# A change to a kernel

A Trainium2 kernel in raw Bass for eight cores. Each change is traced through the code before it is run; then its result is given, and at the end why.

## The inputs

From the reference program:

~~~python
D_MODEL = 1024
BATCH = 8
SEQ = 2048
DEPTH = 1
RET_HEADS = 4
RET_DK = 64
RET_DV = 128
RET_CHUNK = 128
RET_ROPE_BASE = 10000.0
SWA_HEADS = 8
SWA_KV_HEADS = 2
SWA_HEAD_DIM = 64
SWA_GROUP = SWA_HEADS // SWA_KV_HEADS
WINDOW = 128
SWA_BLOCK = WINDOW
NUM_BUCKETS = 32
MAX_DISTANCE = 128
RET_QK = RET_HEADS * RET_DK
RET_V = RET_HEADS * RET_DV
SWA_Q = SWA_HEADS * SWA_HEAD_DIM
SWA_KV = SWA_KV_HEADS * SWA_HEAD_DIM
D_MIX = RET_V + SWA_Q
SPLIT_SIZES = (RET_QK, RET_QK, RET_V, RET_V, SWA_Q, SWA_KV, SWA_KV, SWA_Q)
D_IN = sum(SPLIT_SIZES)
NORM_EPS = 1e-6
GN_EPS = 1e-5
NEG_INF = -1e30
def setup_inputs(seed: int = 0) -> dict:
    key = jax.random.key(seed)
    ks = jax.random.split(key, 9)
    f32 = jnp.float32
    x = jax.random.normal(ks[0], (BATCH, SEQ, D_MODEL), f32)
    norm_w = 1.0 + 0.02 * jax.random.normal(ks[1], (D_MODEL,), f32)
    w_in = jax.random.normal(ks[2], (D_MODEL, D_IN), f32) * D_MODEL ** -0.5
    ret_norm_w = 1.0 + 0.02 * jax.random.normal(ks[3], (RET_V,), f32)
    q_norm_w = 1.0 + 0.02 * jax.random.normal(ks[4], (SWA_HEAD_DIM,), f32)
    k_norm_w = 1.0 + 0.02 * jax.random.normal(ks[5], (SWA_HEAD_DIM,), f32)
    sinks = 0.5 * jax.random.normal(ks[6], (SWA_HEADS,), f32)
    rel_bias = 0.1 * jax.random.normal(ks[7], (NUM_BUCKETS, SWA_HEADS), f32)
    w_out = jax.random.normal(ks[8], (D_MIX, D_MODEL), f32) * D_MIX ** -0.5
    return {"x": x, "norm_w": norm_w, "w_in": w_in, "ret_norm_w": ret_norm_w,
            "q_norm_w": q_norm_w, "k_norm_w": k_norm_w, "sinks": sinks,
            "rel_bias": rel_bias, "w_out": w_out}
~~~

## The kernel

This version passes the check below. Parts that the changes do not touch are left out, as marked.

~~~python
import math
from contextlib import ExitStack
import numpy as np
import concourse.bass as bass
import concourse.mybir as mybir
from concourse.bass_utils import run_bass_kernel_spmd
F32 = mybir.dt.float32
BF16 = mybir.dt.bfloat16
AF = mybir.ActivationFunctionType
ALU = mybir.AluOpType
AX = mybir.AxisListType
D_MODEL = 1024
SEQ = 2048
NT = SEQ // 128
D_IN = 2816
N_CORES = 8
NORM_EPS = 1e-6
GN_EPS = 1e-5
C_QK, C_V, C_RG, C_SQ, C_SKV, C_SG = 0, 512, 1024, 1536, 2048, 2304
LEAD = 4
# ... lines 21 to 42 stand in the diff
    nf = np.maximum(n, 1).astype(np.float32)
    large = max_exact + (np.log(nf / np.float32(max_exact)) / np.float32(math.log(128 / max_exact))
                         * np.float32(32 - max_exact)).astype(np.int32)
    large = np.minimum(large, 31)
    return np.where(n < max_exact, n, large)
def _consts():
    c = {}
    c["ident"] = np.eye(128, dtype=np.float32)
    jj = np.arange(128)[:, None]
    ii = np.arange(128)[None, :]
    c["maskc"] = (ii >= jj).astype(np.float32)
    bk = _t5_bucket_np((127 - np.arange(256)) % 128)
    oh = np.zeros((32, 256), np.float32)
    oh[bk, np.arange(256)] = 1.0
    c["oh"] = np.tile(oh, (3, 1))
    half = 32
    inv_freq = 10000.0 ** (-np.arange(half, dtype=np.float64) / half)
    pos = np.arange(SEQ, dtype=np.float64)
    ang = pos[:, None] * inv_freq[None, :]
    h = np.arange(4, dtype=np.float64)
    gamma = 1.0 - np.exp2(-5.0 - h)
    s = np.concatenate([gamma[None, :] ** (pos[:, None] - SEQ // 2),
                        gamma[None, :] ** (SEQ // 2 - pos[:, None]) * (64.0 ** -0.5)], axis=1)
    rope = np.stack([np.cos(ang)[:, None, :] * s[:, :, None], np.sin(ang)[:, None, :] * s[:, :, None]], axis=1)
    c["rope"] = rope.reshape(SEQ, 512).astype(np.float32)
# ... lines 68 to 70 left out
def build_nc():
    nc = bass.Bass("TRN2", target_bir_lowering=False)
    def din(name, shape):
        return nc.dram_tensor(name, list(shape), F32, kind="ExternalInput").ap()
    x_d = din("x", [SEQ, D_MODEL])
    win_d = din("w_in", [D_MODEL, D_IN])
    wout_d = din("w_out", [D_MODEL, D_MODEL])
# ... lines 78 to 83 stand in the diff
            return es.enter_context(nc.sbuf_tensor("s_" + name, list(shape), dt))
        def sem(name):
            return es.enter_context(nc.semaphore(name))
        def sems(text):
            return [sem(name) for name in text.split()]
        w_in_bf = sb("w_in_bf", [128, 8, D_IN], BF16)
        w_out_bf = sb("w_out_bf", [128, 8, D_MODEL], BF16)
        par = sb("par", [128, P_N])
# ... lines 92 to 94 left out
        mtmp = sb("mtmp", [128, 8])
        eps6 = sb("eps6", [128, 1])
        eps5 = sb("eps5", [128, 1])
        oh_bf = sb("oh_bf", [96, 256], BF16)
        rb3 = sb("rb3", [96, 8], BF16)
# ... lines 100 to 106 stand in the diff
        ss = [sb(f"ss{i}", [128, 4]) for i in range(2)]
        xn = [sb(f"xn{i}", [128, D_MODEL], BF16) for i in range(2)]
        xT = [sb(f"xT{i}", [128, 8, 128], BF16) for i in range(NXT)]
        t1 = sb("t1", [128, 512])
        t2 = sb("t2", [128, 512])
        qkr = [sb(f"qkr{i}", [128, 512], BF16) for i in range(5)]
        qkT = [sb(f"qkT{i}", [128, 4, 128], BF16) for i in range(5)]
        vb = [sb(f"vb{i}", [128, 512], BF16) for i in range(5)]
        gates = sb("gates", [128, 1024])
# ... lines 116 to 124 left out
        ys = sb("ys", [128, 1024])
        mixed = sb("mixed", [128, D_MODEL], BF16)
        Pff = sb("Pff", [128, 1024])
        Pbf = [sb(f"Pbf{i}", [128, 512], BF16) for i in range(4)]
        den = [sb(f"den{i}", [128, 16]) for i in range(2)]
        mT = [sb(f"mT{i}", [128, 8, 128], BF16) for i in range(2)]
        gate_r, gate_s = gates[:, 0:512], gates[:, 512:1024]
        ybuf, gs2 = ys[:, 0:512], ys[:, 512:1024]
        Pf = [Pff[:, 0:512], Pff[:, 512:1024]]
        bank = [es.enter_context(nc.psum_tensor(f"p_b{i}", [128, 512], F32)) for i in range(8)]
# ... lines 135 to 141 stand in the diff
        P_QK = [bank[0], bank[1], bank[2], bank[7]]
        P_V = [bank[5], bank[6], bank[0], bank[1]]
        P_SQ = [bank[2], bank[5], bank[6], bank[7]]
        P_SKV = [bank[0], bank[1], bank[4], bank[3]]
        B_E = [bank[5], bank[6]]
# ... lines 147 to 152 left out
            return P_V[f] if f < LEAD else B_V
        def b_sq(f):
            return P_SQ[f] if f < LEAD else B_SQ
        def b_skv(f):
            return P_SKV[f] if f < LEAD else B_SKV
# ... lines 158 to 169 stand in the diff
        (a_sum, a_ln, a_rs, a_vb, a_sqq, a_sqk, a_vx, a_lnq, a_rq, a_qkT, a_gr, a_gs, a_qnT, a_p, a_lng, a_gn,
         a_e, a_es) = sems(
# ... lines 172 to 182 stand in the diff
            return tile[:, :].rearrange("p (h f d) -> p h f d", h=8, f=2)
        def wait_xT(engine, t):
            if t <= LEAD:
                engine.wait_ge(v_xT, 2 * t + 2)
            else:
                engine.wait_ge(d_xT[t % 2], 16 * ((t - LEAD - 1) // 2 + 1))
        def wait_qkT(engine, t):
            if t < LEAD:
                engine.wait_ge(a_qkT, t + 1)
            else:
                engine.wait_ge(d_qkT[t % 2], 16 * ((t - LEAD) // 2 + 1))
        def wait_qnT(engine, t):
            if t < LEAD:
# ... lines 196 to 218 stand in the diff
            def load_rot(t):
# ... lines 220 to 246 stand in the diff
            def turn_qn(f):
                sp.wait_ge(v_qn, f + 1)
                sp.wait_ge(v_kn, 2 * f + 2)
                if f > LEAD + 1:
                    sp.wait_ge(p_s, n_scores(f - LEAD))
                sp.dma_start_transpose(out=qknT[f % 6][:, :, :], in_=qkn[f % 2][:, :]).then_inc(d_qnT[f % 2], 16)
            def turn_ret(t):
                sp.wait_ge(g_mr, t + 1)
                if t > 1:
                    sp.wait_ge(p_o, 2 * t - 2)
                sp.dma_start_transpose(out=mT[t % 2][:, 0:4, :], in_=mixed[:, 0:512]).then_inc(d_mTr, 16)
            def turn_swa(t):
                sp.wait_ge(v_ms, 2 * t + 2)
                if t > 1:
                    sp.wait_ge(p_o, 2 * t - 2)
                sp.dma_start_transpose(out=mT[t % 2][:, 4:8, :], in_=mixed[:, 512:1024]).then_inc(d_mTs, 16)
# ... lines 263 to 290 stand in the diff
                    turn_swa(t - 1)
                if t + 7 < NT:
                    load_x(t + 7)
                if t + 6 < NT:
# ... lines 295 to 304 stand in the diff
                if f < NT:
                    turn_qn(f)
                if t > 0:
                    store(t - 1, 1)
            turn_swa(NT - 1)
            store(NT - 1, 0)
            store(NT - 1, 1)
            for i in range(2 * NXR):
# ... lines 313 to 319 stand in the diff
                    pe.wait_ge(v_kn, 2)
                    pe.wait_ge(a_vx, 1)
                for c in range(8):
                    ins = pe.transpose(T_X[t][:, c * 128:(c + 1) * 128], xn[t % 2][:, c * 128:(c + 1) * 128], ident[:, :])
                ins.then_inc(p_x, 1)
            def project(t, out, c0, n, done):
# ... lines 326 to 338 stand in the diff
            def proj_qk(f):
                if f > LEAD:
                    pe.wait_ge(v_qn, f)
                project(f, b_qk(f), C_QK, 512, p_qk)
            def proj_v(f):
                if f < 2:
                    pe.wait_ge(a_e, 2)
                if f == 2 or f == 3:
                    pe.wait_ge(v_rot, f - 1)
# ... lines 348 to 353 left out
                project(f, b_v(f), C_V, 512, p_v)
            def proj_sq(f):
                if f == 0:
                    pe.wait_ge(v_rot, 3)
                if f == 1 or f == 2:
                    pe.wait_ge(a_vb, f)
                if f == 3:
                    pe.wait_ge(v_rot, 4)
                if f >= LEAD:
                    pe.wait_ge(v_rot, f + 1)
                project(f, b_sq(f), C_SQ, 512, p_sq)
            def proj_skv(f):
# ... lines 366 to 373 left out
                project(f, b_skv(f), C_SKV, 256, p_skv)
            def proj_rg(t):
# ... lines 376 to 379 left out
                project(t, B_RG, C_RG, 512, p_rg)
            def proj_sg(t):
                if t == 0:
                    pe.wait_ge(v_kn, 2 * LEAD)
                    pe.wait_ge(a_vx, LEAD)
                if t > 0:
# ... lines 386 to 392 stand in the diff
                    pe.wait_ge(a_qkT, f - 1)
                for p in range(4):
                    ins = pe.transpose(T_QK[f][:, p * 128:(p + 1) * 128], qkr[f % 5][:, p * 128:(p + 1) * 128], ident[:, :])
                ins.then_inc(p_tqk, 1)
            def transpose_qn(f):
# ... lines 398 to 407 left out
            def scores_cur(t):
# ... lines 409 to 415 left out
                if t > 1:
                    pe.wait_ge(v_ot, 2 * t - 2)
                for g in range(2):
                    score(t, 0, g, B_SC[g])
            def scores_prev(t):
                pe.wait_ge(v_ms, 2 * t)
# ... lines 422 to 432 left out
            def ret_state(t):
# ... lines 434 to 438 left out
                for p in range(2):
                    ins = pe.matmul(B_KV[:, p * 256:(p + 1) * 256], qkr[t % 5][:, 256 + p * 128:256 + (p + 1) * 128],
# ... lines 441 to 455 left out
            def attend(t):
                pe.wait_ge(g_p, n_scores(t + 1))
                if t + 1 < NT:
                    pe.wait_ge(v_T, 2 * t + 2)
                for g in range(2):
                    if g == 1 and t == 0:
                        pe.wait_ge(a_qnT, LEAD)
                    if g == 1 and t > 0:
                        pe.wait_ge(v_ot, 2 * t - 1)
# ... lines 465 to 472 left out
            def out_proj(t, hf):
                if hf == 0 and t + 1 < NT:
                    pe.wait_ge(a_p, n_scores(t + 2))
                if hf == 0 and t + 1 == NT:
                    pe.wait_ge(v_ms, 2 * NT)
                if hf == 1 and t + 1 < NT:
                    pe.wait_ge(v_sT, 2 * t + 4)
# ... lines 480 to 491 stand in the diff
                        pe.wait_ge(d_mTs, 16 * (t + 1))
                    ins = pe.matmul(B_O[hf][:, :], mT[t % 2][:, c, :], w_out_bf[:, c, hf * 512:(hf + 1) * 512],
                                    start=c == 0, stop=c == 7)
                ins.then_inc(p_o, 1)
            pe.wait_ge(v_oh, 1)
            pe.wait_ge(v_rb, 2)
            for i in range(128):
                ins = pe.matmul(B_E[i // 64][:, (i % 64) * 8:(i % 64 + 1) * 8], oh_bf[:, 127 - i:255 - i], rb3[:, :],
                                start=True, stop=True)
                if i % 64 == 63:
                    ins.then_inc(p_e, 1)
# ... lines 503 to 513 stand in the diff
                transpose_qk(f)
            for f in range(LEAD):
                proj_sq(f)
            for f in range(LEAD):
                proj_skv(f)
# ... lines 519 to 550 left out
        def act_program(act):
            def norm_stat(t):
                act.wait_ge(dx[t % NXS], 16 * (t // NXS + 1))
                if 1 < t < LEAD + 3:
                    act.wait_ge(p_x, t - 1)
                if t >= LEAD + 3:
                    wait_xT(act, t - 2)
                act.activation(xn[t % 2][:, :], xs[t % NXS][:, :], AF.Square,
                               accum_out=ss[t % 2][:, 0:1]).then_inc(a_sum, 1)
                act.wait_ge(a_sum, t + 1)
                if t == 0:
                    act.wait_ge(v_set, 2)
                act.activation(ss[t % 2][:, 1:2], ss[t % 2][:, 0:1], AF.Ln, bias=eps6[:, 0:1],
                               scale=1.0 / D_MODEL).then_inc(a_ln, 1)
                act.wait_ge(a_ln, t + 1)
                act.activation(ss[t % 2][:, 2:3], ss[t % 2][:, 1:2], AF.Exp, scale=-0.5).then_inc(a_rs, 1)
            def bias_exp(half):
                act.wait_ge(p_e, half + 1)
                act.wait_ge(v_mt, 7)
                act.activation(EBp[:, :, half * 64:(half + 1) * 64].rearrange("p h i -> p i h"),
                               B_E[half][:, :].rearrange("p (i h) -> p i h", h=8), AF.Exp,
                               bias=mtmp[:, 5:6], scale=1.0).then_inc(a_e, 1)
# ... lines 573 to 587 left out
            def copy_sv(f):
                if f == 0:
                    act.wait_ge(g_set, 8)
# ... lines 591 to 594 left out
            def qk_norm(f):
                act.wait_ge(v_redq, f + 1)
                act.wait_ge(v_redk, f + 1)
                act.activation(ssq[f % 5][:, 10:20], ssq[f % 5][:, 0:10], AF.Ln, bias=eps6[:, 0:1],
                               scale=1.0 / 64).then_inc(a_lnq, 1)
# ... lines 600 to 602 left out
                act.activation(ssq[f % 5][:, 20:30], ssq[f % 5][:, 10:20], AF.Exp, scale=-0.5).then_inc(a_rq, 1)
# ... lines 604 to 611 left out
            def gate_ret(t):
                act.wait_ge(p_rg, t + 1)
                if t > 0:
                    act.wait_ge(g_mr, t)
                act.activation(gate_r, B_RG[:, :], AF.Silu).then_inc(a_gr, 1)
            def gate_swa(t):
                act.wait_ge(p_sg, t + 1)
                if t > 0:
                    act.wait_ge(g_gs, 2 * t)
                act.activation(gate_s, B_SG[:, :], AF.Silu).then_inc(a_gs, 1)
            def exps(t, which):
                for g in range(2):
                    n = n_scores(t) + 2 * which + g
                    act.wait_ge(p_s, n + 1)
                    if n > 1:
                        act.wait_ge(g_p, n - 1)
                    act.activation(Pf[n % 2], (B_SP if which else B_SC)[g][:, :], AF.Exp, bias=mtmp[:, 6:7],
                                   scale=1.0).then_inc(a_p, 1)
            def gn_norm(t):
                act.wait_ge(v_ag, t + 1)
                b = bmv[t % 2]
                act.activation(b[:, 8:12], b[:, 0:8].rearrange("p (h s) -> p h s", s=2)[:, :, 1], AF.Ln,
                               bias=eps5[:, 0:1], scale=1.0).then_inc(a_lng, 1)
# ... lines 635 to 637 left out
                act.activation(b[:, 12:16], b[:, 8:12], AF.Exp, scale=-0.5).then_inc(a_gn, 1)
            norm_stat(0)
            norm_stat(1)
            act.wait_ge(v_mt, 7)
            act.activation(esink[:, :], par[:, P_SK:P_SK + 8], AF.Exp, bias=mtmp[:, 4:5], scale=1.0).then_inc(a_es, 1)
            bias_exp(0)
            bias_exp(1)
            norm_stat(2)
            norm_stat(3)
            for f in range(LEAD):
                copy_v(f)
                copy_qkT(f)
            for f in range(LEAD):
                square_q(f)
            norm_stat(4)
            square_k(0)
            copy_sv(0)
            for f in range(LEAD):
                qk_norm(f)
                if f + 1 < LEAD:
                    square_k(f + 1)
                    copy_sv(f + 1)
                if f > 0:
# ... lines 661 to 666 stand in the diff
                if f < NT:
# ... lines 668 to 675 stand in the diff
                    copy_sv(f)
                gn_norm(t)
                if f < NT:
                    qk_norm(f)
# ... lines 680 to 691 stand in the diff
                    dve.tensor_copy(xT[t][:, hf * 4:(hf + 1) * 4, :],
                                    T_X[t][:, hf * 512:(hf + 1) * 512].rearrange("p (c t) -> p c t", c=4)).then_inc(v_xT, 1)
            def rotate(f):
# ... lines 695 to 703 stand in the diff
                    dve.wait_ge(a_lnq, f - 4)
                dve.tensor_reduce(ssq[f % 5][:, 8:10], sqj[:, 512:640].rearrange("p (h d) -> p h d", h=2), AX.X,
                                  ALU.add).then_inc(v_redk, 1)
            def sum_q(f):
                dve.wait_ge(a_sqq, f + 1)
                if f > 4:
                    dve.wait_ge(a_lnq, f - 4)
                dve.tensor_reduce(ssq[f % 5][:, 0:8], sqj[:, 0:512].rearrange("p (h d) -> p h d", h=8), AX.X,
                                  ALU.add).then_inc(v_redq, 1)
            def scale_qk(f):
# ... lines 714 to 719 left out
                dve.tensor_tensor(qkn[f % 2][:, 0:512].rearrange("p (h g d) -> p h g d", h=4, g=2),
                                  b_sq(f)[:, :].rearrange("p (g h d) -> p h g d", g=2, h=4), rrq, ALU.mult).then_inc(v_qn, 1)
                if f == 0:
                    dve.wait_ge(v_kwq, 2)
                for g in range(2):
                    dve.scalar_tensor_tensor(qkn[f % 2][:, 512 + g * 64:512 + (g + 1) * 64], b_skv(f)[:, g * 64:(g + 1) * 64],
                                             ssq[f % 5][:, 28 + g:29 + g], kwq_bc[:, g * 64:(g + 1) * 64],
                                             ALU.mult, ALU.mult).then_inc(v_kn, 1)
            def mask_ret(t):
# ... lines 729 to 732 left out
                for hh in range(2):
                    dve.tensor_tensor(view[:, :, hh, :], B_PS[hh][:, 0:256].rearrange("p (a i) -> p a i", a=2),
                                      par[:, P_MC:P_MC + 128].unsqueeze(1).to_broadcast([128, 2, 128]),
                                      ALU.mult).then_inc(v_sT, 1)
            def update_state(t):
# ... lines 738 to 740 left out
                for hh in range(2):
# ... lines 742 to 745 left out
                    else:
                        dve.tensor_tensor(Tst[lo:lo + 64, :, :], Tst[lo:lo + 64, :, :], kv, ALU.add).then_inc(v_T, 1)
            def state_bf(t):
                if t == 0:
                    dve.wait_ge(g_set, 8)
# ... lines 751 to 767 left out
            def normalize(t):
                dve.wait_ge(a_gn, t + 1)
                if t > 0:
                    dve.wait_ge(g_mr, t)
                for h in range(4):
                    ins = dve.tensor_scalar(ybuf[:, h * 128:(h + 1) * 128], B_PR[:, h * 128:(h + 1) * 128],
                                            bmv[t % 2][:, 2 * h:2 * h + 1], bmv[t % 2][:, 12 + h:13 + h],
                                            ALU.subtract, ALU.mult)
                ins.then_inc(v_y, 1)
            def denominators(t, g):
# ... lines 778 to 781 left out
                if t > 1:
                    dve.wait_ge(g_gs, 2 * t - 2)
                dve.tensor_tensor(den[t % 2][:, g * 4:(g + 1) * 4], out[:, :, 64], esink[:, g * 4:(g + 1) * 4],
                                  ALU.add).then_inc(v_den, 1)
                dve.wait_ge(v_den, 2 * t + g + 1)
                dve.reciprocal(den[t % 2][:, 8 + g * 4:8 + (g + 1) * 4],
                               den[t % 2][:, g * 4:(g + 1) * 4]).then_inc(v_rec, 1)
            def mix_swa(t, g):
                dve.wait_ge(g_gs, 2 * t + g + 1)
# ... lines 791 to 793 left out
                dve.tensor_tensor(mixed[:, 512 + g * 256:512 + (g + 1) * 256].rearrange("p (h d) -> p h d", h=4),
                                  out[:, :, 0:64], gs2[:, g * 256:(g + 1) * 256].rearrange("p (h d) -> p h d", h=4),
                                  ALU.mult).then_inc(v_ms, 1)
            def residual(t, hf):
                dve.wait_ge(p_o, 2 * t + hf + 1)
                dve.wait_ge(dxr[t % NXR], 16 * (t // NXR + 1))
                dve.tensor_tensor(xr[t % NXR][:, hf * 512:(hf + 1) * 512], B_O[hf][:, :],
                                  xr[t % NXR][:, hf * 512:(hf + 1) * 512], ALU.add).then_inc(v_ot, 1)
            dve.memset(eps6[:, :], NORM_EPS).then_inc(v_set, 1)
            dve.memset(eps5[:, :], GN_EPS).then_inc(v_set, 1)
            dve.wait_ge(d_ohb, 16)
            dve.tensor_copy(oh_bf[:, :], t1[0:96, 0:256]).then_inc(v_oh, 1)
            rb, res = t1[0:96, 256:264], t1[0:96, 272:280]
            dve.tensor_copy(rb3[:, :], rb).then_inc(v_rbm, 1)
            dve.wait_ge(v_rbm, 1)
            dve.tensor_tensor(res, rb, rb3[:, :], ALU.subtract).then_inc(v_rbm, 1)
# ... lines 810 to 812 left out
            dve.tensor_tensor(res, res, rbm[:, :], ALU.subtract).then_inc(v_rbm, 1)
            dve.tensor_copy(rb3[32:64, :], rbm[32:64, :]).then_inc(v_rb, 1)
            dve.wait_ge(v_rbm, 4)
            dve.tensor_copy(rb3[64:96, :], t1[64:96, 272:280]).then_inc(v_rb, 1)
            dve.wait_ge(d_par, 16)
            dve.tensor_copy(ident[:, :], par[:, P_ID:P_ID + 128]).then_inc(v_ident, 1)
            qkw = t2[:, 0:64]
            dve.tensor_tensor(qkw, par[:, P_QW:P_QW + 64], par[:, P_KW:P_KW + 64], ALU.mult).then_inc(v_qkw, 1)
            dve.wait_ge(v_qkw, 1)
            dve.tensor_reduce(mtmp[:, 0:1], qkw, AX.X, ALU.max, apply_absolute_value=True).then_inc(v_mt, 1)
            dve.tensor_reduce(mtmp[:, 1:2], par[:, P_SK:P_SK + 8], AX.X, ALU.max).then_inc(v_mt, 1)
            dve.tensor_reduce(mtmp[:, 2:3], par[:, P_RB:P_RB + 256], AX.X, ALU.max).then_inc(v_mt, 1)
            for g in range(2):
                dve.tensor_scalar(kwq_bc[:, g * 64:(g + 1) * 64], qkw, 0.125, None, ALU.mult,
                                  ALU.bypass).then_inc(v_kwq, 1)
            dve.wait_ge(v_mt, 3)
            dve.tensor_scalar(mtmp[:, 5:6], mtmp[:, 2:3], -1.0, None, ALU.mult, ALU.bypass)
            dve.scalar_tensor_tensor(mtmp[:, 3:4], mtmp[:, 0:1], 8.0, mtmp[:, 2:3], ALU.mult, ALU.add).then_inc(v_mt, 1)
            dve.wait_ge(v_mt, 4)
            dve.scalar_tensor_tensor(mtmp[:, 4:5], mtmp[:, 3:4], mtmp[:, 1:2], mtmp[:, 1:2], ALU.max,
                                     ALU.max).then_inc(v_mt, 1)
            dve.wait_ge(v_mt, 5)
# ... lines 835 to 871 stand in the diff
            scale_qk(0)
# ... lines 873 to 897 stand in the diff
                if t + 1 < NT:
                    state_bf(t)
                if f < NT:
                    sum_q(f)
                    sum_k(f)
                normalize(t)
                if t > 0:
                    residual(t - 1, 0)
# ... lines 906 to 913 stand in the diff
                denominators(t, 1)
# ... lines 915 to 935 stand in the diff
                    pool.wait_ge(p_kv, f - LEAD)
                a, b, o = halves(t1), halves(t2), halves(qkr[f % 5])
                pool.tensor_tensor(o[:, :, 0, :], a[:, :, 0, :], b[:, :, 1, :], ALU.subtract).then_inc(g_qkr, 1)
                pool.tensor_tensor(o[:, :, 1, :], a[:, :, 1, :], b[:, :, 0, :], ALU.add).then_inc(g_qkr, 1)
            def weigh_scores(t, which):
                EB = EBp if which else EBc
                if t == 0:
                    pool.wait_ge(v_ebc, 1)
                if t == 1 and which:
                    pool.wait_ge(v_ebp, 1)
                if t > 0:
                    pool.wait_ge(p_pv, 2 * t)
                for g in range(2):
                    n = n_scores(t) + 2 * which + g
                    pool.wait_ge(a_p, n + 1)
                    pool.tensor_tensor(Pbf[2 * g + which][:, :], Pf[n % 2],
                                       EB[:, g * 4:(g + 1) * 4, :].rearrange("p h i -> p (h i)"),
                                       ALU.mult).then_inc(g_p, 1)
            def mix_ret(t):
# ... lines 955 to 958 left out
                pool.tensor_tensor(mixed[:, 0:512], ybuf, gate_r, ALU.mult).then_inc(g_mr, 1)
            def gate_den(t, g):
                pool.wait_ge(v_rec, 2 * t + g + 1)
                pool.wait_ge(a_gs, t + 1)
                if t > 0:
                    pool.wait_ge(v_ms, 2 * t)
                pool.tensor_tensor(gs2[:, g * 256:(g + 1) * 256].rearrange("p (h d) -> p h d", h=4),
                                   gate_s[:, g * 256:(g + 1) * 256].rearrange("p (h d) -> p h d", h=4),
                                   den[t % 2][:, 8 + g * 4:8 + (g + 1) * 4].unsqueeze(2).to_broadcast([128, 4, 64]),
                                   ALU.mult).then_inc(g_gs, 1)
            for i in range(2):
# ... lines 970 to 1024 stand in the diff
            block.vector(dve_program)
            block.gpsimd(pool_program)
            block.sync(sp_program)
    return nc
_CONSTS = None
def kernel(x, norm_w, w_in, ret_norm_w, q_norm_w, k_norm_w, sinks, rel_bias, w_out):
    global _CONSTS
    if _CONSTS is None:
        _CONSTS = _consts()
    f = lambda a: np.ascontiguousarray(np.asarray(a, dtype=np.float32))
# ... lines 1035 to 1044 stand in the diff
    in_maps = [dict(shared, x=np.ascontiguousarray(x[i])) for i in range(N_CORES)]
    res = run_bass_kernel_spmd(nc, in_maps, core_ids=list(range(N_CORES)))
    return np.stack([np.asarray(r["out"], dtype=np.float32).reshape(SEQ, D_MODEL) for r in res.results], axis=0)
~~~

## The check

Each version is built for the chip and then run in the instruction-level simulator with its race detector on. The run must end, and the outputs must be finite and agree with the reference within bounds. A version can fail by a data race, a semaphore race, a deadlock, NaN or inf, wrong values, a read of memory that it has not written, or a refusal by the build. The simulator fills memory that was never written with NaN and refuses most reads of bytes that still belong to an earlier tile. The race detector takes semaphore waits and drains, with what follows from them, as order. Queue order serves between TensorE's matmuls and transposes, except in the row-tile case below; on another engine it does not order a compute instruction's write after an earlier compute instruction's read, whatever the distance. It also counts as data races, when nothing orders them, two engines on one PSUM bank and 32-partition quadrant, reads included; two matmuls from different row tiles of one tiling mode into one bank and quadrant; and two Pool instructions in which different Q7 cores both read or both write the same 16 partitions, the cores being counted from each operand's start partition. A wait on an engine's compute instruction covers its earlier compute instructions. Most reads of SBUF or PSUM bytes last written under another tensor's name are refused, padding included.

## Change 1, to the kernel above

~~~diff
--- before.py
+++ after.py
@@ -21,22 +21,9 @@
 NXS = 4
 NXR = 3
 NXT = 7
-P_NW, P_RW, P_QW, P_KW, P_SK, P_RB, P_ID, P_MC, P_N = 0, 8, 16, 80, 144, 152, 408, 536, 664
-W_FRONT = [(0, c0, 512, c, 2) for c0 in (C_QK, C_V, C_SQ) for c in (0, 2, 4, 6)]
-W_FRONT += [(0, C_SKV, 256, c, 4) for c in (0, 4)]
-W_GATES = [(0, c0, 512, c, 2) for c0 in (C_RG, C_SG) for c in (0, 2, 4, 6)]
-W_OUT = [(1, c0, 512, c, 2) for c0 in (0, 512) for c in (0, 2, 4, 6)]
-PIECES = W_FRONT + W_GATES + W_OUT
-N_FRONT = len(W_FRONT)
-LATE_SLOTS = (0, 1, 2, 3, 5, 6)
-def piece_slot(n):
-    return n % 10 if n < N_FRONT else LATE_SLOTS[(n - N_FRONT) % 6]
-def slot_turn(n):
-    return sum(piece_slot(m) == piece_slot(n) for m in range(n + 1))
-def casts_done(n):
-    return sum(p[4] // 2 for p in PIECES[:n + 1])
-def pieces_of(matrix, c0):
-    return [n for n, p in enumerate(PIECES) if p[0] == matrix and p[1] == c0]
+P_RW, P_QW, P_KW, P_SK, P_RB, P_ID, P_MC, P_N = 0, 4, 68, 132, 140, 396, 524, 652
+PIECES = [(C_QK, 512, c, 2) for c in (0, 2, 4, 6)] + [(c0, 512, c, 4) for c0 in (C_V, C_SQ) for c in (0, 4)]
+PIECES += [(C_SKV, 256, 0, 8)] + [(c0, 512, c, 4) for c0 in (C_RG, C_SG) for c in (0, 4)]
 def _t5_bucket_np(n):
     n = np.asarray(n, dtype=np.int32)
     max_exact = 16
@@ -78,6 +65,7 @@
     par_d = din("par", [128, P_N])
     ohb_d = din("ohb", [96, 264])
     rope_d = din("rope", [SEQ, 512])
+    nwb_d = din("nwb", [128, D_MODEL])
     out_d = nc.dram_tensor("out", [SEQ, D_MODEL], F32, kind="ExternalOutput").ap()
     with ExitStack() as es:
         def sb(name, shape, dt=F32):
@@ -100,7 +88,8 @@
         rbm = sb("rbm", [96, 8], BF16)
         EBc = sb("EBc", [128, 8, 128])
         EBp = sb("EBp", [128, 8, 128])
-        st = [sb(f"st{i}", [128, D_MODEL]) for i in range(4)]
+        wr = [sb(f"wr{i}", [128, D_MODEL]) for i in range(3)]
+        nwb = sb("nwb", [128, D_MODEL])
         xs = [sb(f"xs{i}", [128, D_MODEL]) for i in range(NXS)]
         xr = [sb(f"xr{i}", [128, D_MODEL]) for i in range(NXR)]
         rt = [sb(f"rt{i}", [128, 512]) for i in range(4)]
@@ -135,7 +124,6 @@
         def bank_bf(i):
             return bank[i][:, :].bitcast(BF16)
         Tst = par[:, P_RB:P_RB + 256].rearrange("p (a e) -> p a e", a=2)
-        wslot = [st[0], st[1], st[2], st[3], xr[0], xr[1], xr[2], Pff, gates, ys]
         B_QK, B_V, B_SQ, B_SKV, B_RG, B_SG = bank[0], bank[1], bank[0], bank[1], bank[2], bank[3]
         B_SC, B_SP, B_PS = [bank[6], bank[4]], [bank[5], bank[7]], [bank[6], bank[4]]
         B_KV, B_PR, B_O, B_PV = bank[5], bank[4], [bank[7], bank[6]], [bank[5], bank[7]]
@@ -158,12 +146,14 @@
         dx = [sem(f"x_in{i}") for i in range(NXS)]
         dxr = [sem(f"x_again{i}") for i in range(NXR)]
         drt = [sem(f"rope_in{i}") for i in range(4)]
-        dw = [sem(f"weights_in{i}") for i in range(10)]
+        dw = [sem(f"weights_in{i}") for i in range(len(PIECES))]
+        dwo = [sem(f"wout_swa_in{i}") for i in range(2)]
+        dwr = [sem(f"wout_ret_in{i}") for i in range(4)]
         d_xT = [sem(f"xT_in{i}") for i in range(2)]
         d_qkT = [sem(f"qkT_in{i}") for i in range(2)]
         d_qnT = [sem(f"qnT_in{i}") for i in range(2)]
         d_mTr, d_mTs = sems("mT_ret mT_swa")
-        d_par, d_ohb = sems("par_in ohb_in")
+        d_par, d_ohb, d_nwb = sems("par_in ohb_in nwb_in")
         d_out = [sem(f"out{i}") for i in range(2 * NXR)]
         (p_e, p_x, p_qk, p_v, p_sq, p_skv, p_tqk, p_rg, p_sg, p_tqn, p_s, p_ps, p_kv, p_pr, p_pv, p_o) = sems(
             "pe_bias pe_xT pe_qk pe_v pe_sq pe_skv pe_qkT pe_rg pe_sg pe_qnT pe_s pe_ps pe_kv pe_pr pe_pv pe_o")
@@ -172,11 +162,11 @@
             "act_sum act_ln act_rs act_vb act_sqq act_sqk act_vext act_lnq act_rq act_qkT act_gr act_gs act_qnT "
             "act_P act_lng act_gn act_E act_esink")
         (v_set, v_ident, v_oh, v_rb, v_rbm, v_xT, v_rot, v_redq, v_redk, v_qn, v_kn, v_sT, v_T, v_Tb, v_bn, v_ag, v_y, v_den,
-         v_rec, v_ms, v_ot, v_qkw, v_mt, v_kwq, v_ebc, v_ebp, v_cast) = sems(
+         v_rec, v_ms, v_ot, v_qkw, v_mt, v_kwq, v_ebc, v_ebp, v_cast, v_xn, v_qkr) = sems(
             "dve_set dve_ident dve_oh dve_rb dve_rbm dve_xT dve_rot dve_redq dve_redk dve_qn dve_kn dve_sT dve_T dve_Tb dve_bn "
-            "dve_ag dve_y dve_den dve_rec dve_ms dve_ot dve_qkw dve_mt dve_kwq dve_EBc dve_EBp dve_cast")
-        g_set, g_xn, g_qkr, g_p, g_mr, g_gs, g_cast = sems(
-            "pool_set pool_xn pool_qkr pool_P pool_mr pool_gs pool_cast")
+            "dve_ag dve_y dve_den dve_rec dve_ms dve_ot dve_qkw dve_mt dve_kwq dve_EBc dve_EBp dve_cast "
+            "dve_xn dve_qkr")
+        g_set, g_qkr, g_p, g_mr, g_gs = sems("pool_set pool_qkr pool_P pool_mr pool_gs")
         def rot_view(table):
             return table.rearrange("p (h d) -> p h d", h=8).unsqueeze(2).to_broadcast([128, 8, 2, 32])
         def halves(tile):
@@ -196,23 +186,20 @@
                 engine.wait_ge(a_qnT, t + 1)
             else:
                 engine.wait_ge(d_qnT[t % 2], 16 * ((t - LEAD) // 2 + 1))
-        def cast_operands(n, k):
-            matrix, c0, cols, first, _ = PIECES[n]
-            c = first + k
-            out = (w_out_bf if matrix else w_in_bf)[:, c, c0:c0 + cols]
-            scale = P_RW if matrix else P_NW
-            return out, wslot[piece_slot(n)][:, k * cols:(k + 1) * cols], par[:, scale + c:scale + c + 1]
+        def wait_xn(engine, t):
+            engine.wait_ge(v_xn, t + 1)
+        def wait_qkr(engine, f):
+            if f < LEAD:
+                engine.wait_ge(v_qkr, 2 * f + 2)
+            else:
+                engine.wait_ge(g_qkr, 2 * (f - LEAD) + 2)
         def sp_program(sp):
             def load_x(t):
                 if t >= NXS:
-                    sp.wait_ge(g_xn, t - NXS + 1)
+                    wait_xn(sp, t - NXS)
                 sp.dma_start(out=xs[t % NXS][:, :], in_=x_d[t * 128:(t + 1) * 128, :]).then_inc(dx[t % NXS], 16)
             def load_xr(t):
-                if t < NXR:
-                    last = max(n for n in range(len(PIECES)) if piece_slot(n) == 4 + t)
-                    sp.wait_ge(v_cast, casts_done(last))
-                    sp.wait_ge(g_cast, casts_done(last))
-                else:
+                if t >= NXR:
                     sp.wait_ge(d_out[2 * (t % NXR)], 16 * (t // NXR))
                     sp.wait_ge(d_out[2 * (t % NXR) + 1], 16 * (t // NXR))
                 sp.dma_start(out=xr[t % NXR][:, :], in_=x_d[t * 128:(t + 1) * 128, :]).then_inc(dxr[t % NXR], 16)
@@ -220,27 +207,21 @@
                 if t >= 4:
                     sp.wait_ge(v_rot, t - 3)
                 sp.dma_start(out=rt[t % 4][:, :], in_=rope_d[t * 128:(t + 1) * 128, :]).then_inc(drt[t % 4], 16)
-            def load_w(matrix, c0):
-                for n in pieces_of(matrix, c0):
-                    _, _, cols, first, chunks = PIECES[n]
-                    before = [m for m in range(n) if piece_slot(m) == piece_slot(n)]
-                    if before:
-                        sp.wait_ge(v_cast, casts_done(before[-1]))
-                        sp.wait_ge(g_cast, casts_done(before[-1]))
-                    src = (wout_d if matrix else win_d).rearrange("(c p) n -> p c n", p=128)
-                    sp.dma_start(out=wslot[piece_slot(n)][:, :].rearrange("p (c n) -> p c n", c=chunks),
-                                 in_=src[:, first:first + chunks, c0:c0 + cols]).then_inc(dw[piece_slot(n)], 16)
+            def load_wr(c):
+                if c >= 3:
+                    sp.wait_ge(v_cast, c - 2)
+                sp.dma_start(out=wr[c % 3][:, :], in_=wout_d[c * 128:(c + 1) * 128, :]).then_inc(dwr[c], 16)
             def store(t, hf):
                 sp.wait_ge(v_ot, 2 * t + hf + 1)
                 sp.dma_start(out=out_d[t * 128:(t + 1) * 128, hf * 512:(hf + 1) * 512],
                              in_=xr[t % NXR][:, hf * 512:(hf + 1) * 512]).then_inc(d_out[2 * (t % NXR) + hf], 16)
             def turn_x(t):
-                sp.wait_ge(g_xn, t + 1)
+                wait_xn(sp, t)
                 if t >= NXT:
                     sp.wait_ge(p_sg, t - NXT + 1)
                 sp.dma_start_transpose(out=xT[t % NXT][:, :, :], in_=xn[t % 2][:, :]).then_inc(d_xT[t % 2], 16)
             def turn_qk(f):
-                sp.wait_ge(g_qkr, 2 * f + 2)
+                wait_qkr(sp, f)
                 if f > LEAD:
                     sp.wait_ge(p_pr, f - LEAD)
                 sp.dma_start_transpose(out=qkT[f % 5][:, :, :], in_=qkr[f % 5][:, :]).then_inc(d_qkT[f % 2], 16)
@@ -263,28 +244,23 @@
             load_x(0)
             sp.dma_start(out=t1[0:96, 0:264], in_=ohb_d).then_inc(d_ohb, 16)
             sp.dma_start(out=par[:, :], in_=par_d).then_inc(d_par, 16)
+            sp.dma_start(out=nwb[:, :], in_=nwb_d).then_inc(d_nwb, 16)
             load_x(1)
-            load_w(0, C_QK)
+            load_x(2)
             load_rot(0)
-            load_x(2)
-            load_rot(1)
             load_x(3)
-            load_w(0, C_V)
-            load_rot(2)
-            load_rot(3)
-            load_w(0, C_SQ)
-            load_w(0, C_SKV)
+            for t in range(1, 4):
+                load_rot(t)
             load_x(4)
+            load_x(5)
             load_rot(4)
-            load_w(0, C_RG)
-            load_x(5)
-            load_w(0, C_SG)
             turn_x(LEAD + 1)
             load_x(6)
-            load_w(1, 0)
             load_xr(0)
+            for c in range(3):
+                load_wr(c)
             load_rot(5)
-            load_w(1, 512)
+            load_wr(3)
             for t in range(NT):
                 f = t + LEAD
                 if t > 0:
@@ -295,10 +271,10 @@
                     load_rot(t + 6)
                 if t + 1 < NT:
                     load_xr(t + 1)
-                if f < NT:
-                    turn_qk(f)
                 if f + 2 < NT:
                     turn_x(f + 2)
+                if f < NT:
+                    turn_qk(f)
                 if t > 0:
                     store(t - 1, 0)
                 turn_ret(t)
@@ -313,7 +289,7 @@
                 sp.wait_ge(d_out[i], 16 * len(range(i // 2, NT, NXR)))
         def pe_program(pe):
             def transpose_x(t):
-                pe.wait_ge(g_xn, t + 1)
+                wait_xn(pe, t)
                 if t == 2 or t == 3:
                     pe.wait_ge(v_xT, 2 * (t - 1))
                 if t == LEAD:
@@ -326,13 +302,9 @@
                 wait_xT(pe, t)
                 for c in range(8):
                     if t == 0:
-                        last = [m for m in pieces_of(0, c0) if PIECES[m][3] <= c][-1]
-                        half = PIECES[last][4] // 2
-                        k = c - PIECES[last][3]
-                        if k < half:
-                            pe.wait_ge(v_cast, casts_done(last) - half + k + 1)
-                        if k >= half:
-                            pe.wait_ge(g_cast, casts_done(last) - half + k - half + 1)
+                        for m, piece in enumerate(PIECES):
+                            if piece[0] == c0 and piece[2] == c:
+                                pe.wait_ge(dw[m], 16)
                     ins = pe.matmul(out[:, 0:n], xT[t % NXT][:, c, :], w_in_bf[:, c, c0:c0 + n],
                                     start=c == 0, stop=c == 7)
                 ins.then_inc(done, 1)
@@ -386,7 +358,7 @@
                     pe.wait_ge(a_gs, t)
                 project(t, B_SG, C_SG, 512, p_sg)
             def transpose_qk(f):
-                pe.wait_ge(g_qkr, 2 * f + 2)
+                wait_qkr(pe, f)
                 if f == 0 or f == 1:
                     pe.wait_ge(v_xT, 2 * (f + 3))
                 if f == 2 or f == 3:
@@ -480,12 +452,10 @@
                 if hf == 1 and t + 1 == NT:
                     pe.wait_ge(v_ot, 2 * t)
                 for c in range(8):
-                    if t == 0:
-                        last = [m for m in pieces_of(1, hf * 512) if PIECES[m][3] <= c][-1]
-                        if c % 2 == 0:
-                            pe.wait_ge(v_cast, casts_done(last))
-                        if c % 2 == 1:
-                            pe.wait_ge(g_cast, casts_done(last))
+                    if t == 0 and c < 4:
+                        pe.wait_ge(v_cast, c + 1)
+                    if t == 0 and c == 4:
+                        pe.wait_ge(dwo[hf], 16)
                     if c == 0:
                         pe.wait_ge(d_mTr, 16 * (t + 1))
                     if c == 4:
@@ -503,11 +473,11 @@
             pe.wait_ge(v_ident, 1)
             transpose_x(0)
             transpose_x(1)
+            transpose_x(2)
             proj_qk(0)
             proj_qk(1)
-            transpose_x(2)
+            transpose_x(3)
             proj_qk(2)
-            transpose_x(3)
             proj_qk(3)
             for f in range(LEAD):
                 proj_v(f)
@@ -661,6 +631,7 @@
                     copy_qnT(f - 1)
             norm_stat(5)
             copy_qnT(3)
+            norm_stat(6)
             for t in range(NT):
                 f = t + LEAD
                 exps(t, 0)
@@ -668,8 +639,8 @@
                     copy_v(f)
                 if t > 0:
                     exps(t, 1)
-                if f + 2 < NT:
-                    norm_stat(f + 2)
+                if f + 3 < NT:
+                    norm_stat(f + 3)
                 if f < NT:
                     square_q(f)
                     square_k(f)
@@ -680,12 +651,16 @@
                 gate_ret(t)
                 gate_swa(t)
         def dve_program(dve):
-            def cast(n):
-                half = PIECES[n][4] // 2
-                dve.wait_ge(dw[piece_slot(n)], 16 * slot_turn(n))
-                for k in range(half):
-                    out, landed, scale = cast_operands(n, k)
-                    dve.tensor_scalar(out, landed, scale, None, ALU.mult, ALU.bypass).then_inc(v_cast, 1)
+            def cast_wr(c):
+                dve.wait_ge(dwr[c], 16)
+                dve.tensor_scalar(w_out_bf[:, c, :], wr[c % 3][:, :], par[:, P_RW + c:P_RW + c + 1], None, ALU.mult,
+                                  ALU.bypass).then_inc(v_cast, 1)
+            def norm_x(t):
+                dve.wait_ge(a_rs, t + 1)
+                if t == 0:
+                    dve.wait_ge(d_nwb, 16)
+                dve.scalar_tensor_tensor(xn[t % 2][:, :], xs[t % NXS][:, :], ss[t % 2][:, 2:3], nwb[:, :], ALU.mult,
+                                         ALU.mult).then_inc(v_xn, 1)
             def copy_xT(t):
                 dve.wait_ge(p_x, t + 1)
                 for hf in range(2):
@@ -695,9 +670,15 @@
                 dve.wait_ge(p_qk, f + 1)
                 dve.wait_ge(drt[f % 4], 16 * (f // 4 + 1))
                 if f > 0:
-                    dve.wait_ge(g_qkr, 2 * f)
+                    wait_qkr(dve, f - 1)
                 dve.tensor_tensor(halves(t1), halves(b_qk(f)), rot_view(rt[f % 4][:, 0:256]), ALU.mult)
                 dve.tensor_tensor(halves(t2), halves(b_qk(f)), rot_view(rt[f % 4][:, 256:512]), ALU.mult).then_inc(v_rot, 1)
+            def rotate_early(f):
+                rotate(f)
+                dve.wait_ge(v_rot, f + 1)
+                a, b, o = halves(t1), halves(t2), halves(qkr[f % 5])
+                dve.tensor_tensor(o[:, :, 0, :], a[:, :, 0, :], b[:, :, 1, :], ALU.subtract).then_inc(v_qkr, 1)
+                dve.tensor_tensor(o[:, :, 1, :], a[:, :, 1, :], b[:, :, 0, :], ALU.add).then_inc(v_qkr, 1)
             def sum_k(f):
                 dve.wait_ge(a_sqk, f + 1)
                 if f > 4:
@@ -835,37 +816,26 @@
             dve.tensor_tensor(mtmp[:, 6:7], mtmp[:, 2:3], mtmp[:, 4:5], ALU.subtract).then_inc(v_mt, 1)
             dve.wait_ge(v_mt, 6)
             dve.tensor_scalar(mtmp[:, 4:5], mtmp[:, 4:5], -1.0, None, ALU.mult, ALU.bypass).then_inc(v_mt, 1)
-            qk, v_, sq, skv = pieces_of(0, C_QK), pieces_of(0, C_V), pieces_of(0, C_SQ), pieces_of(0, C_SKV)
-            rg, sg = pieces_of(0, C_RG), pieces_of(0, C_SG)
+            norm_x(0)
+            norm_x(1)
             copy_xT(0)
-            cast(qk[0])
+            norm_x(2)
             copy_xT(1)
-            cast(qk[1])
-            cast(qk[2])
-            cast(qk[3])
-            rotate(0)
-            rotate(1)
+            norm_x(3)
             copy_xT(2)
-            cast(v_[0])
-            cast(v_[1])
+            rotate_early(0)
             copy_xT(3)
-            rotate(2)
-            cast(v_[2])
-            cast(v_[3])
-            rotate(3)
-            cast(sq[0])
+            rotate_early(1)
             dve.wait_ge(a_e, 2)
             dve.tensor_tensor(EBc[:, :, :], EBp[:, :, :],
                               par[:, P_MC:P_MC + 128].unsqueeze(1).to_broadcast([128, 8, 128]), ALU.mult).then_inc(v_ebc, 1)
-            cast(sq[1])
+            rotate_early(2)
             dve.wait_ge(v_ebc, 1)
             dve.tensor_tensor(EBp[:, :, :], EBp[:, :, :], EBc[:, :, :], ALU.subtract).then_inc(v_ebp, 1)
-            cast(sq[2])
-            cast(sq[3])
-            cast(skv[0])
+            rotate_early(3)
             sum_q(0)
-            cast(skv[1])
             sum_q(1)
+            norm_x(4)
             sum_q(2)
             sum_q(3)
             sum_k(0)
@@ -873,25 +843,18 @@
             sum_k(1)
             scale_qk(1)
             copy_xT(LEAD)
-            cast(rg[0])
             sum_k(2)
             scale_qk(2)
-            cast(rg[1])
+            norm_x(5)
             sum_k(3)
             scale_qk(3)
-            cast(rg[2])
-            cast(rg[3])
             for t in range(NT):
                 f = t + LEAD
                 if f < NT:
                     rotate(f)
-                if t == 0:
-                    cast(sg[0])
-                    cast(sg[1])
+                if f + 2 < NT:
+                    norm_x(f + 2)
                 mask_ret(t)
-                if t == 0:
-                    cast(sg[2])
-                    cast(sg[3])
                 if t + 1 < NT:
                     update_state(t)
                 stats(t)
@@ -906,8 +869,8 @@
                 if f < NT:
                     scale_qk(f)
                 if t == 0:
-                    for n in pieces_of(1, 0):
-                        cast(n)
+                    cast_wr(0)
+                    cast_wr(1)
                 if t > 0:
                     residual(t - 1, 1)
                 denominators(t, 0)
@@ -915,21 +878,11 @@
                 mix_swa(t, 0)
                 mix_swa(t, 1)
                 if t == 0:
-                    for n in pieces_of(1, 512):
-                        cast(n)
+                    cast_wr(2)
+                    cast_wr(3)
             residual(NT - 1, 0)
             residual(NT - 1, 1)
         def pool_program(pool):
-            def cast(n):
-                half = PIECES[n][4] // 2
-                pool.wait_ge(dw[piece_slot(n)], 16 * slot_turn(n))
-                for k in range(half, 2 * half):
-                    out, landed, scale = cast_operands(n, k)
-                    pool.tensor_scalar(out, landed, scale, 1.0, ALU.mult, ALU.mult).then_inc(g_cast, 1)
-            def scale_x(t):
-                pool.wait_ge(a_rs, t + 1)
-                pool.tensor_scalar(xn[t % 2][:, :], xs[t % NXS][:, :], ss[t % 2][:, 2:3], 1.0, ALU.mult,
-                                   ALU.mult).then_inc(g_xn, 1)
             def rotate(f):
                 pool.wait_ge(v_rot, f + 1)
                 if f > LEAD:
@@ -970,55 +923,24 @@
                 pool.memset(Tb[i][:, :, :], 0.0).then_inc(g_set, 1)
             for i in range(6):
                 pool.memset(vext[i][:, :, :], 1.0).then_inc(g_set, 1)
-            pool.wait_ge(d_par, 16)
-            qk, v_, sq, skv = pieces_of(0, C_QK), pieces_of(0, C_V), pieces_of(0, C_SQ), pieces_of(0, C_SKV)
-            rg, sg = pieces_of(0, C_RG), pieces_of(0, C_SG)
-            scale_x(0)
-            cast(qk[0])
-            scale_x(1)
-            cast(qk[1])
-            cast(qk[2])
-            cast(qk[3])
-            rotate(0)
-            rotate(1)
-            scale_x(2)
-            cast(v_[0])
-            scale_x(3)
-            cast(v_[1])
-            cast(v_[2])
-            rotate(2)
-            cast(v_[3])
-            rotate(3)
-            for n in sq + skv:
-                cast(n)
-            scale_x(4)
-            for n in rg:
-                cast(n)
-            scale_x(5)
+            win = win_d.rearrange("(c p) n -> p c n", p=128)
+            for n, (c0, cols, first, chunks) in enumerate(PIECES):
+                pool.dma_start(out=w_in_bf[:, first:first + chunks, c0:c0 + cols],
+                               in_=win[:, first:first + chunks, c0:c0 + cols]).then_inc(dw[n], 16)
+            wout = wout_d.rearrange("(c p) n -> p c n", p=128)
+            for hf in range(2):
+                pool.dma_start(out=w_out_bf[:, 4:8, hf * 512:(hf + 1) * 512],
+                               in_=wout[:, 4:8, hf * 512:(hf + 1) * 512]).then_inc(dwo[hf], 16)
             for t in range(NT):
                 f = t + LEAD
-                if t == 0:
-                    for n in sg[0:2]:
-                        cast(n)
                 weigh_scores(t, 0)
                 if f < NT:
                     rotate(f)
-                if t == 0:
-                    for n in sg[2:4]:
-                        cast(n)
                 if t > 0:
                     weigh_scores(t, 1)
-                if f + 2 < NT:
-                    scale_x(f + 2)
-                if t == 0:
-                    for n in pieces_of(1, 0):
-                        cast(n)
                 mix_ret(t)
                 gate_den(t, 0)
                 gate_den(t, 1)
-                if t == 0:
-                    for n in pieces_of(1, 512):
-                        cast(n)
         with nc.Block() as block:
             block.tensor(pe_program)
             block.scalar(act_program)
@@ -1035,10 +957,10 @@
     row = lambda a: np.broadcast_to(f(a).reshape(1, -1), (128, np.size(a)))
     x = f(x)
     par = np.concatenate([
-        f(norm_w).reshape(8, 128).T, f(ret_norm_w).reshape(4, 128).T, np.ones((128, 4), np.float32),
+        f(ret_norm_w).reshape(4, 128).T,
         row(q_norm_w), row(k_norm_w), row(sinks), row(rel_bias), _CONSTS["ident"], _CONSTS["maskc"]], axis=1)
     shared = {
-        "w_in": f(w_in), "w_out": f(w_out), "par": np.ascontiguousarray(par), "rope": _CONSTS["rope"],
+        "w_in": f(w_in), "w_out": f(w_out), "nwb": np.ascontiguousarray(row(norm_w)), "par": np.ascontiguousarray(par), "rope": _CONSTS["rope"],
         "ohb": np.ascontiguousarray(np.concatenate([_CONSTS["oh"], np.tile(f(rel_bias), (3, 1))], axis=1)),
     }
     nc = build_nc()
~~~

### Trace

1. Hunks in order.
- Constants: `P_NW` and the slot helpers go. `par` shrinks from 664 to 652 columns, and `PIECES` becomes 13 tuples.
- Input `nwb` [128,1024]. Tiles `st` (4) go; `wr` (3) and `nwb` arrive.
- `wslot` goes. `dw` has one semaphore per piece; `dwo`, `dwr`, `d_nwb`, `v_xn`, `v_qkr` are new; `g_xn`, `g_cast` go.
- Helpers `wait_xn`, `wait_qkr`.
- SP: `load_wr`, a new prologue order, `turn_x` before `turn_qk`.
- PE: weight waits on `dw`, `v_cast`, `dwo`; `transpose_x(2)` and `transpose_x(3)` move earlier.
- ACT: `norm_stat(6)` added before the loop, `norm_stat(f + 3)` in it.
- DVE: `norm_x`, `cast_wr`, `rotate_early`; the casts go.
- Pool: casting DMAs arrive, the casts and `scale_x` go; `rotate` remains only for f >= 4.
- Host: `par` and `nwb` arrays.

2. Space and layout. `st` was 4 x 4096 = 16384 bytes per partition; `wr` plus `nwb` is 12288 + 4096 = 16384. `par` loses 48 bytes. Offsets: 4 columns for `P_RW`, then 4, 68, 132, 140 (256 wide), 396, 524, 652. The host concatenation gives 4+64+64+8+256+128+128 = 652. This closes.

3. Weights. Pool issues `dma_start` from fp32 DRAM to bf16 SBUF. The Trainium skill's DMA page ties casting to DMAs issued from GpSimd, which these are. QK pieces start at chunks 0, 2, 4, 6, and `project` waits `dw[m]` >= 16 where `piece[2] == c`. For V, SQ, RG and SG it waits at chunks 0 and 4; for SKV at chunk 0. Each semaphore has one DMA, so 16 means landed. For `w_out`, chunks 0..3 wait `v_cast` c+1 and chunks 4..7 wait `dwo[hf]`. Writers match readers.

4. Norm scale folding. `norm_x` multiplies `xs`, `ss[:, 2:3]` and `nwb`; both SBUF tensor inputs start at partition 0. `d_nwb` is waited at t = 0. `par` is read at `P_RW` after DVE's earlier `d_par` wait. The first four rows of `w_out` still get the retention weight, and the last four formerly got ones. Values agree.

5. `xn`, `xs` and `ss` reuse. `norm_stat(2)` waits `p_x` >= 1, and `transpose_x(0)` waits `v_xn` >= 1, so the DVE read of `ss[0]` and the PE read of `xn[0]` precede the rewrite. `norm_stat(6)` waits `p_x` >= 5; `norm_stat(7)` uses `wait_xT(act, 5)`, which is `d_xT[1]` >= 16. `load_x(4)` waits `v_xn` >= 1, which also covers ACT's read through `a_rs`. Ordered.

6. Early rotation. `rotate_early(0)` writes `t1` and `t2`, waits `v_rot` >= 1, then makes two increments of `v_qkr`. `rotate_early(1)` enters through `wait_qkr(dve, 0)`, `v_qkr` >= 2, before it overwrites `t1`. At f = 4, `wait_qkr(dve, 3)` asks `v_qkr` >= 8, the final count; at f = 5 it asks `g_qkr` >= 2, which Pool's first rotate gives. The earlier reads of `t1` for `rb3` precede PE's `v_rb` wait and so precede `p_qk`. No race here.

7. Prologue up to `sum_q`. `transpose_x(2)` needs `v_xT` >= 2 from `copy_xT(0)`, which DVE issues after `norm_x(1)`. `norm_x(2)` needs `a_rs` 3: `norm_stat(2)` on ACT needs `p_x` 1, and `bias_exp` before it needs `p_e` and `v_mt` 7, both produced earlier. `norm_x(3)` needs `a_rs` 4, whose `norm_stat(3)` needs `p_x` 2. `proj_sq(0)` waits `v_rot` 3 and `proj_sq(3)` waits `v_rot` 4, all issued on DVE before `sum_q(0)`. No stall so far.

8. `norm_x(4)` placement: can DVE pass it? DVE now runs `sum_q(0)`, `sum_q(1)`, `norm_x(4)`, `sum_q(2)`, `sum_q(3)`. `norm_x(4)` opens with `dve.wait_ge(a_rs, t + 1)`, that is `a_rs` >= 5. Only `norm_stat` increments `a_rs`, once per call, so the fifth increment belongs to `norm_stat(4)`.
On ACT the order is
`for f in range(LEAD): square_q(f)` and then `norm_stat(4)`.
So `square_q(3)` must have issued before the fifth `a_rs`.

9. Does `square_q(3)` depend on `sum_q(2)`? The body of `square_q` is left out. The printed readers settle the buffer: `sum_q` reads `sqj[:, 0:512]` for every f, with no `f` index, so `sqj` is one tensor, and `sum_q(f)` waits `a_sqq` >= f+1 for its contents. The squares of f = 3 overwrite those of f = 2, so the passing version must order `square_q(3)` after `sum_q(2)` has read; without such a wait it would be a data race and wrong sums. Whatever semaphore expresses it, only DVE reaching `sum_q(2)` can satisfy it.

10. Running it by hand. `square_q(0)`, `sum_q(0)`, `square_q(1)`, `sum_q(1)`, `square_q(2)` complete; `a_sqq` = 3 and `v_redq` = 2. ACT reaches `square_q(3)` and needs `sum_q(2)`. DVE sits at `norm_x(4)` with `a_rs` = 4, needing 5. ACT gives the fifth only after `square_q(3)`. DVE reaches `sum_q(2)` only after `norm_x(4)`. The cycle is closed: `square_q(3)` -> `sum_q(2)` -> `norm_x(4)` -> `norm_stat(4)` -> `square_q(3)`. In the former version `scale_x(4)` stood on Pool, so DVE never waited for `a_rs` there.

11. Could another engine break the cycle? Pool, SP and PE increment neither `a_rs` nor `v_redq`. The waits stand in instruction streams that run in order on each engine, so no schedule avoids it.

12. Remaining places. `norm_x(5)` stands after `scale_qk(2)`, while `norm_stat(5)` follows `qk_norm(3)` and the `copy_qnT` calls on ACT; `qk_norm(3)` waits `v_redk` >= 4 from `sum_k(3)`, which DVE issues after `norm_x(5)`. `act.wait_ge(v_redk, f + 1)` is printed, so this is a second cycle of the same kind, resting on printed lines alone: `norm_x(5)` needs `a_rs` 6, `norm_stat(5)` stands after the loop that contains `qk_norm(3)`, and that needs `sum_k(3)`.

13. Weighing. Weights, layout, counts and reuse hold. Two circular waits between ACT and DVE are met in the prologue: the first rests on the single `sqj` buffer, the second on printed waits alone. Either is certain on every schedule, and no race was found before them. The forecast is that the run stops with DVE at `norm_x(4)`, or at the latest at `norm_x(5)`.

Verdict before the run: it deadlocks (chance of passing: 2 in 100).

### Result

The version deadlocked.

~~~text
DeadlockException: Deadlock detected!
simulate(): machine quiescent with 5 timeline(s) still parked — deadlock:
  Core 0: ACT waits for DVE, DVE waits for ACT.
  Core 0: ACT is stuck at I-2384 (EventSemaphore, just before kernel.py:552): dve_redq (Sem188) is 2 and must be >= 3. DVE I-3167 (TensorReduce, kernel.py:692) would add 1, but comes 3 instructions after I-3164, where DVE is stuck; 13 more instructions would add to it.
  Core 0: DVE is stuck at I-3164 (EventSemaphore, just before kernel.py:662): act_rs (Sem165) is 4 and must be >= 5. ACT I-2392 (Activation, kernel.py:536) would add 1, but comes 8 instructions after I-2384, where ACT is stuck; 11 more instructions would add to it.
  Core 0: SP is stuck at I-4718 (EventSemaphore, just before kernel.py:222): dve_xn (Sem208) is 4 and must be >= 6. DVE I-3165 (TensorScalarPtr, kernel.py:662) would add 1, but comes 1 instruction after I-3164, where DVE is stuck; 11 more instructions would add to it.
  Core 0: PL is stuck at I-4308 (EventSemaphore, just before kernel.py:904): act_P (Sem176) is 0 and must be >= 1. ACT I-2452 (Activation, kernel.py:598) would add 1, but comes 68 instructions after I-2384, where ACT is stuck; 61 more instructions would add to it.
  Core 0: PE is stuck at I-404 (EventSemaphore, just before kernel.py:373): dve_qn (Sem190) is 0 and must be >= 1. DVE I-3173 (TensorTensor, kernel.py:701) would add 1, but comes 9 instructions after I-3164, where DVE is stuck; 15 more instructions would add to it.
~~~

## Trying a fix

Steps 9, 10 and 12 found both circular waits; in the first, `dve_redq` 2 of 3 holds ACT and `act_rs` 4 of 5 holds DVE. The repair moves `norm_x(4)` and `norm_x(5)` behind `sum_q(3)` and `scale_qk(3)`. A third, `load_wr(3)` ahead of `load_x(7)`, is mended too.

~~~diff
--- before.py
+++ after.py
@@ -261,5 +261,4 @@
                 load_wr(c)
             load_rot(5)
-            load_wr(3)
             for t in range(NT):
                 f = t + LEAD
@@ -278,4 +277,6 @@
                 if t > 0:
                     store(t - 1, 0)
+                if t == 0:
+                    load_wr(3)
                 turn_ret(t)
                 if f < NT:
@@ -836,7 +837,7 @@
             sum_q(0)
             sum_q(1)
-            norm_x(4)
             sum_q(2)
             sum_q(3)
+            norm_x(4)
             sum_k(0)
             scale_qk(0)
@@ -846,7 +847,7 @@
             sum_k(2)
             scale_qk(2)
-            norm_x(5)
             sum_k(3)
             scale_qk(3)
+            norm_x(5)
             for t in range(NT):
                 f = t + LEAD
~~~

The moved calls follow the sums and scales that ACT needs before `norm_stat(4)` and `norm_stat(5)`. `load_wr(3)` needed `cast_wr(0)`, behind `sum_q(4)`, behind ACT's `norm_stat(7)`, which needed `load_x(7)`, behind `load_wr(3)`; it now follows `load_x(7)` and still precedes `cast_wr(3)`'s need. Counts and space stay. The risk is PE's left-out order around `transpose_qn`, plus races that the deadlock hid; passing is more likely than not. Chance of passing: 80 in 100.

The patched version passed the check.

The pass confirms the reordered version in the simulator; it was not run on a chip. The patch cures the circular waits and adds no wait. `norm_x(4)` follows `sum_q(3)`, though `sum_q(2)` would do for `square_q(3)`. `norm_x(5)` likewise follows `scale_qk(3)`, and `load_wr(3)` moves into the loop, so some early issue is given up. The moves of `norm_x(5)` and `load_wr(3)` were not tested alone. PE's left-out order remained a stated risk.

## Why change 1 failed

Each engine runs its instruction stream in order, so a wait must not stand ahead of an instruction on the same engine that its own producer needs. The case of `norm_x(5)` follows from the kernel's printed order and waits. Before the change `scale_x(4)` and `scale_x(5)` stood on Pool, so DVE never waited for `a_rs`.

The rule also covers a DMA load on its issuing engine. `load_wr(3)` waits for a DVE cast, and SP may not hold `load_x(7)` behind it while the path to that cast runs through `norm_stat(7)`. The old `load_w(1, 512)` also waited for casts behind `sum_q(4)` on DVE, those of the first two pieces of `pieces_of(1, 0)`. But ACT's `norm_stat` ahead of `square_q(4)` was then `norm_stat(6)`, and `load_x(6)` stood ahead of that load on SP.

The Trainium skill's page on debugging hangs lists unsatisfiable waits as a cause, so a chip would hang too.

The trace in hindsight. The forecast was right, and by the reported cause. Steps 8 to 10 decided it. Step 9 rested on the left-out body of `square_q`; the message bears it out. Step 12's second cycle is sound on printed waits, but its "`norm_stat(5)` follows `qk_norm(3)` and the `copy_qnT` calls" is false in part: `copy_qnT(0)` to `copy_qnT(2)` precede it and `copy_qnT(3)` follows. Step 13 counts two cycles between ACT and DVE, which is right, and so is its "at the latest at `norm_x(5)`". The trace did not look for a third cycle, which lies later and runs through SP's `load_wr(3)`; the patched version also removes it. Step 4's "first four rows of `w_out`" are its first four chunks of 128 rows; its conclusion stands.

To carry over. When work that waits on one engine's results moves to a different in-order engine, list both streams and check that every wait's producer can be reached without any later instruction of the waiting engine. Do the same for a DMA load whose wait sits in front of other loads on its issuing engine.
